# A change to a kernel

A Trainium2 kernel in Tile for eight cores. Each change is traced through the code before it is run; then its result is given, and at the end why.

## The inputs

From the reference program:

~~~python
D_MODEL = 2048
BATCH = 1
SEQ = 512
DEPTH = 1
A_HEAD_DIM = 128
A_WIDTH = D_MODEL // 2
A_HEADS = A_WIDTH // A_HEAD_DIM
A_CHUNK = 64
B_HEAD_DIM = 128
B_WIDTH = D_MODEL // 2
B_HEADS = B_WIDTH // B_HEAD_DIM
Q_BLOCK = 128
D_FF = -(-(8 * D_MODEL) // (3 * 256)) * 256
N_IN = 4 * A_WIDTH + 3 * B_WIDTH + B_HEADS + 2 * D_MODEL
RMS_EPS = 1e-6
kernel_name = "hgrn2_fox_gated_parallel_sandwich_block"
_drawn_inputs = setup_float32
def setup_float32(seed: int = 0) -> dict:
    key = jax.random.key(0)
    ks = jax.random.split(key, 14)
    f32 = jnp.float32
    def dense(k, fan_in, fan_out):
        return jax.random.normal(k, (DEPTH, fan_in, fan_out), f32) * fan_in ** -0.5
    def gain(k, n):
        return 1.0 + 0.02 * jax.random.normal(k, (DEPTH, n), f32)
    return {
        "x": jax.random.normal(ks[0], (BATCH, SEQ, D_MODEL), f32),
        "w_in": dense(ks[1], D_MODEL, N_IN),
        "b_fox_f": 0.1 * jax.random.normal(ks[2], (DEPTH, B_HEADS), f32),
        "hgrn_lb_logits": jax.random.normal(ks[3], (DEPTH + 1, A_WIDTH), f32),
        "hgrn_norm_w": gain(ks[4], A_HEAD_DIM),
        "w_up_a": dense(ks[5], A_WIDTH, D_MODEL),
        "w_up_b": dense(ks[6], B_WIDTH, D_MODEL),
        "w_o": dense(ks[7], D_MODEL, D_MODEL),
        "norm_mix_pre": gain(ks[8], D_MODEL),
        "norm_mix_post": gain(ks[9], D_MODEL),
        "norm_ffn_pre": gain(ks[10], D_MODEL),
        "norm_ffn_post": gain(ks[11], D_MODEL),
        "w_ffn_in": dense(ks[12], D_MODEL, 2 * D_FF),
        "w_ffn_down": dense(ks[13], D_FF, D_MODEL),
    }
def setup_float32(seed=0):
    import zlib
    import numpy as np
    out = dict(_drawn_inputs(seed))
    spreads = {}
    factors = {'b_fox_f': 3.012,
     'hgrn_norm_w': 5.039,
     'norm_mix_post': 3.387,
     'norm_ffn_pre': 3.452,
     'norm_ffn_post': 5.033}
    for name, (base, spread) in spreads.items():
        noise = np.random.default_rng([zlib.crc32(name.encode()), seed]).standard_normal(out[name].shape)
        drawn = base * np.exp(spread * noise) if base else spread * noise
        out[name] = __import__('jax').numpy.asarray(drawn.astype(out[name].dtype))
    for name, factor in factors.items():
        out[name] = (out[name] * factor).astype(out[name].dtype)
    return out
def setup_inputs():
    return {k: jnp.asarray(v).astype(jnp.bfloat16) for k, v in setup_float32(0).items()}
~~~

## The kernel

This version passes the check below. Parts that the changes do not touch are left out, as marked.

~~~python
from contextlib import ExitStack
from concourse import mybir
import concourse.bass as bass
from concourse.masks import make_identity
ALL = ("core_a", "core_b", "hbm")
BF = mybir.dt.bfloat16
F32 = mybir.dt.float32
I32 = mybir.dt.int32
ACT = mybir.ActivationFunctionType
ALU = mybir.AluOpType
AX = mybir.AxisListType
S, D, HD, FF = 512, 2048, 128, 5632
EPS = 1e-6
def input_shard_spec():
    return {
        "x": (None, ALL, None),
        "b_fox_f": (None, ALL),
        "hgrn_lb_logits": (None, ALL),
        "w_up_a": (None, None, ALL),
        "w_up_b": (None, None, ALL),
        "w_o": (None, None, ALL),
        "w_ffn_down": (None, None, ALL),
# ... lines 23 to 26 left out
def kernel(tc, ins, outs):
# ... lines 28 to 30 left out
    V, A, G, T = nc.vector, nc.scalar, nc.gpsimd, nc.tensor
    with tc.sbuf_pool(name="sb", bufs=1) as sb, tc.psum_pool(name="ps", bufs=1) as ps:
        def st(shape, dt, name, tag=None, bufs=1):
            return sb.tile(shape, dt, name=name, tag=tag or name, bufs=bufs)
        cur = [sb]
        def et(shape, dt, name, tag=None, bufs=1):
            return cur[0].tile(shape, dt, name=name, tag=tag or name, bufs=bufs)
        NB = {"mm": 3, "hx": 2, "fx": 2, "up": 1}
        def pt(tag, name, dt=F32):
            return ps.tile([128, 512 if dt == F32 else 1024], dt, name=name, tag=tag, bufs=NB[tag])
# ... lines 41 to 43 left out
        xoS = wof[0:64, D : 2 * D].rearrange("p (r f) -> p r f", r=8)
        nc.sync.dma_start(out=xs, in_=ins["x"][0])
        vecs = st([16, 128], BF, "vecs")
        nc.sync.dma_start(out=vecs[0:16], in_=ins["norm_mix_pre"][0].rearrange("(k p) -> k p", p=128))
        pid = nc.sync.partition_id()
        warm = st([128, 4], F32, "warm")
        V.memset(warm[:], 1.0)
# ... lines 51 to 53 left out
        def wslice(dst, col0, width, parts=1):
            n = 16 // parts
            for k0 in range(0, 16, n):
                nc.sync.dma_start(out=dst[:, k0 : k0 + n], in_=w_in[:, k0 : k0 + n, bass.ds(pid * width + col0, width)])
        pida = nc.scalar.partition_id()
        nc.scalar.dma_start(out=w1[:, :, 0:128], in_=w_in[:, :, bass.ds(pida * 128 + 1024, 128)])
# ... lines 60 to 63 left out
        with nc.allow_non_contiguous_dma(reason="gate columns"):
            nc.sync.dma_start(out=wbm, in_=w_in[:, bass.ds(pid * 2, 2), 7168:7176])
        bf_b = st([128, 1], BF, "bf_b")
        hnw_b = st([128, 1], BF, "hnw_b")
        hnw = st([128, 1], F32, "hnw")
        nc.sync.dma_start(out=w2[:, 0:5, 0:256], in_=w_in[:, 0:5, bass.ds(pid * 256 + 7176, 256)])
        wu = st([128, 2, 8, 256], BF, "wu")
        wpost = st([128, 256], BF, "wpost")
# ... lines 72 to 77 left out
        def gate(src):
            nc.sync.dma_start(out=held[:], in_=src)
        def load_wf(t, k0):
            n_ = t.shape[1]
            for j in range(n_):
                wfk[k0 + j] = t[:, j]
            ks = slice(k0, k0 + n_)
            for lo, n, off in ((0, 704, 0), (768, 640, FF), (704, 64, FF + 640)):
                nc.sync.dma_start(out=t[:, :, lo : lo + n], in_=wfi[:, ks, bass.ds(pid * 704 + off, n)])
        ms = ExitStack()
        ms.enter_context(tc.manual_schedule())
# ... lines 89 to 105 left out
        def xga(k, lo, n):
            return xg0[:, k, lo : lo + n] if k < 2 else xg[:, k // 2, lo : lo + n, k % 2]
        jA, xTm = front[0:64, 0:D], front[:, D : D + 1024].rearrange("p (a t k) -> p a t k", a=8, k=2)
        xT0 = front[:, D : D + 128].rearrange("p (k t) -> p k t", k=2)
        NA = 1120
# ... lines 111 to 113 left out
        G.affine_select(out=tri[:], in_=tri[:], pattern=[[1, 512]], compare_op=ALU.is_ge, fill=0.0, base=0, channel_multiplier=-1)
        G.memset(negm[:], 0.0)
        G.affine_select(out=negm[:], in_=negm[:], pattern=[[-1, 128]], compare_op=ALU.is_ge, fill=-1e30, base=0, channel_multiplier=1)
# ... lines 117 to 121 left out
        A.activation(jA[:, 0:NA], xs[:, 0:NA], ACT.Square, accum_out=sspart[:, 0:1])
        V.tensor_tensor_reduce(jA[:, NA:D], xs[:, NA:D], xs[:, NA:D], 1.0, 0.0, ALU.mult, ALU.add, sspart[:, 1:2])
        sv = st([64, 1], F32, "sv")
        V.tensor_scalar(sv[:], sspart[:, 1:2], D * EPS, None, op0=ALU.add)
        sx = st([64, 1], F32, "sx")
        A.activation(sx[:], sspart[:, 0:1], ACT.Sqrt, bias=sv[:])
# ... lines 128 to 172 left out
        with nc.allow_non_contiguous_dma(reason="lower bound logits"):
            nc.sync.dma_start(out=lbc[:], in_=ins["hgrn_lb_logits"].rearrange("a n -> n a"))
        nc.sync.dma_start(out=w2[:, 5:7, 0:256], in_=w_in[:, 5:7, bass.ds(pid * 256 + 7176, 256)])
        nc.sync.dma_start(out=w2[:, 7:10, 0:256], in_=w_in[:, 7:10, bass.ds(pid * 256 + 7176, 256)])
        wslice(w1[:, :, 128:256], 0, 128, 2)
        nc.sync.dma_start(out=w2[:, 10:16, 0:256], in_=w_in[:, 10:16, bass.ds(pid * 256 + 7176, 256)])
        with nc.allow_non_contiguous_dma(reason="single gate column"):
            nc.sync.dma_start(out=bf_b[:], in_=ins["b_fox_f"][0].partition_broadcast(128))
            nc.sync.dma_start(out=hnw_b[:], in_=ins["hgrn_norm_w"].rearrange("a n -> n a"))
        wslice(w1[:, :, 256:384], 6144, 128, 2)
        wslice(w1[:, :, 644:772], 4096, 128)
# ... lines 184 to 196 left out
        def at(shape, dt, name, tag=None, bufs=1):
            return mb.tile(shape, dt, name=name, tag=tag or name, bufs=bufs)
        h2v = [og[:, 0].rearrange("p i r f -> p (i r f)").rearrange("p (r m f) -> p r m f", r=8, m=2), mg[:, 0]]
        x2 = at([128, 4, 256], F32, "x2")
        with tc.sbuf_pool(name="early", bufs=1) as eb:
            cur[0] = eb
            def hsl(h):
                return slice(256 * h, 256 * h + 256)
            def proj(dst, w, col, h):
                for k in range(16):
                    T.matmul(dst, w[:, k, col : col + 128], xga(k, 256 * h, 256), start=(k == 0), stop=(k == 15))
                    yield
            def gates(h, ab):
                p = pt("mm", "pg")
                pv2 = p[:].rearrange("p (m t) -> p m t", m=2)
                for m in range(2):
                    yield from proj(pv2[:, m], w2, ab * 256 + m * 128, h)
                t_ = at([128, 2, 256], BF, "gth")
                A.activation(t_[:], pv2, ACT.Tanh, scale=0.5)
                V.tensor_scalar(gs_t[:, :, ab, hsl(h)], t_[:], 0.5, 0.5, op0=ALU.mult, op1=ALU.add)
            def gates_m(h, m):
                p = pt("mm" if h == 0 else ("up", "fx")[m], "pgm")
                yield from proj(p[:, 0:256], w2, m * 128, h)
                t_ = at([128, 256], BF, "gth")
                A.activation(t_[:], p[:, 0:256], ACT.Tanh, scale=0.5)
                V.tensor_scalar(gs_t[:, m, 0, hsl(h)], t_[:], 0.5, 0.5, op0=ALU.mult, op1=ALU.add)
            fTs, qds, K0s, Q0s, ths = {}, {}, {}, {}, {}
            def proj_f(h):
                p = pt("mm" if h == 0 else "fx", "pf")
                yield from proj(p[:, 0:256], w1, 0, h)
                th = et([128, 256], F32, "th", tag="sc", bufs=2)
                A.activation(th[:], p[:, 0:256], ACT.Tanh, scale=0.5)
                fT = et([128, 256], F32, "fT", bufs=2)
                V.tensor_scalar(fT[:], th[:], hom[:], hop[:], op0=ALU.mult, op1=ALU.add)
                K0 = et([128, 256], BF, f"K0{h}", tag=f"K{h}", bufs=3)
                V.tensor_scalar(K0[:], th[:], nhom[:], hom[:], op0=ALU.mult, op1=ALU.add)
                fTs[h], K0s[h] = fT, K0
            def proj_q(h):
                p = pt("mm", "pq")
                yield from proj(p[:, 0:256], w1, 128, h)
                qd = et([128, 256], BF, "qd", bufs=2)
                A.copy(qd[:], p[:, 0:256])
                Q0 = et([128, 256], BF, f"Q0{h}", tag=f"Q{h}", bufs=3)
                V.tensor_tensor(Q0[:], p[:, 0:256], fTs[h][:], op=ALU.mult)
                qds[h], Q0s[h] = qd, Q0
# ... lines 242 to 244 left out
            def tok(c, p, lo, n):
                for k in range(16):
                    T.matmul(p[:, 0:n], xga(k, 128 * c, 128), w1[:, k, lo : lo + n], start=(k == 0), stop=(k == 15))
                    yield
            def proj_v(c):
                p = pt("mm", "pv")
                yield from tok(c, p, 256, 129)
                A.copy(vb[:, c], p[:, 0:128])
                if c == 0:
                    V.tensor_copy(bfx[:], bf_b[:])
                    V.tensor_scalar(hnw[:], hnw_b[:], 0.5 * float(HD) ** 0.5, None, op0=ALU.mult)
                V.tensor_scalar(zf[:, c : c + 1], p[:, 128:129], bfx[:], None, op0=ALU.add)
            def proj_tok(c):
                p = pt("mm", "ptok")
                yield from tok(c, p, 388, 256)
                tg = et([128, 128], F32, "tg")
                A.activation(tg[:], p[:, 128:256], ACT.Tanh, scale=0.5)
                V.tensor_copy(vi[:, c], p[:, 0:128])
                V.scalar_tensor_tensor(sg[:, c], tg[:], 1.0, p[:, 128:256], op0=ALU.add, op1=ALU.mult)
            def proj_bq(h):
                p = pt("mm", "pbq")
                yield from proj(p[:, 0:256], w1, 644, h)
                A.mul(bq[:, hsl(h)], p[:, 0:256], HD ** -0.5)
            def proj_bk(h):
                p2 = pt("mm", "pbk")
                yield from proj(p2[:, 0:256], w1, 772, h)
                A.copy(bk[:, hsl(h)], p2[:, 0:256])
# ... lines 272 to 274 left out
            def hgrn_levels(h, LV, hook=lambda: None):
# ... lines 276 to 281 left out
                def small(l, kl, ql):
                    for c in range(2):
                        for j in range(4):
                            o = c * 128 + j * 32
                            T.matmul(pdv[32 * j : 32 * j + 32, l, c, :], kl[:, o : o + 32], ql[:, o : o + 32], start=True, stop=True)
                K, Q = [K0s[h]], [Q0s[h]]
                tot = fTs[h]
                small(5, K[0], qds[h])
                for l in range(8):
# ... lines 291 to 308 left out
                    B = 1 << l
                    n2 = 256 // (2 * B)
                    tv = tot[:].rearrange("p (n two) -> p n two", two=2)
                    def halves(t):
                        return t[:].rearrange("p (n two b) -> p n two b", two=2, b=B)
                    if l < 7 or h == 1:
                        Qn = et([128, 256], BF, f"Q{l + 1}{h}", tag=f"Q{h}", bufs=3)
                        q0, q1 = halves(Q[l]), halves(Qn)
                        V.tensor_tensor(q1[:, :, 1, :], q0[:, :, 1, :], tv[:, :, 0:1].to_broadcast([128, n2, B]), op=ALU.mult)
                        G.tensor_copy(q1[:, :, 0, :], q0[:, :, 0, :])
                        Q.append(Qn)
                    if l < 7 or h == 0:
                        Kn = et([128, 256], BF, f"K{l + 1}{h}", tag=f"K{h}", bufs=3)
                        k0, k1 = halves(K[l]), halves(Kn)
# ... lines 323 to 332 left out
                def merge():
                    dm = et([128, 6, 2, 32], BF, "dm")
                    V.tensor_tensor(dm[:], pdv, masks[:].unsqueeze(2).to_broadcast([128, 6, 2, 32]), op=ALU.mult)
                    dsum = et([128, 2, 32], F32, "dsum")
                    V.tensor_reduce(dsum[:], dm[:].rearrange("p l c t -> p c t l"), axis=AX.X, op=ALU.add)
                    for i in range(2):
                        V.tensor_copy(sD[64 * i : 64 * i + 32, c0, 64 * i + 32 : 64 * i + 64], pm5[64 * i : 64 * i + 32])
                    for j in range(4):
                        G.tensor_copy(sD[32 * j : 32 * j + 32, c0, 32 * j : 32 * j + 32], dsum[32 * j : 32 * j + 32])
# ... lines 342 to 355 left out
            def hgrn_out1(h):
# ... lines 357 to 368 left out
                for c2 in range(2):
                    jk = et([128, 128], BF, "jk", bufs=2)
                    A.activation(jk[:], poa[:, c2 * 128 : c2 * 128 + 128], ACT.Square, accum_out=ssa[:, c2 : c2 + 1])
                V.tensor_scalar(ssa[:], ssa[:], HD * EPS, None, op0=ALU.add)
                ra = et([128, 2], F32, "ra")
                G.tensor_tensor(ra[:], ssa[:], mhalf[:, 0:2], op=ALU.pow)
                oaps[h] = (poa, ra)
            def hgrn_norm(h):
                poa, ra = oaps[h]
                oa = et([128, 2, 128], BF, "oa")
                for c2 in range(2):
                    V.scalar_tensor_tensor(oa[:, c2], poa[:, c2 * 128 : c2 * 128 + 128], ra[:, c2 : c2 + 1], sg[:, 2 * h + c2], op0=ALU.mult, op1=ALU.mult)
                oaps[h] = oa
            def hgrn_out2(h):
                oa = oaps[h]
                tpo = pt("hx", "tpo", BF)
                for c2 in range(2):
                    T.transpose(tpo[:, c2 * 128 : c2 * 128 + 128], oa[:, c2], ident[:])
                oaT = et([128, 256], BF, f"oaT{h}", tag="oaT")
                V.tensor_scalar(oaT[:], tpo[:, 0:256], hnw[:], None, op0=ALU.mult)
                oaTs[h] = oaT
# ... lines 390 to 393 left out
            def fox_tiles():
                if not once:
                    once["cum"] = et([128, S], F32, "cum")
                    once["lfb"] = et([128, 2, 4, 128], BF, "lfb")
                return once["cum"], once["lfb"]
            lzs = {}
            def fox_gate1(h):
                c0 = slice(2 * h, 2 * h + 2)
                az = et([128, 2], F32, "az")
                A.activation(az[:], zf[:, c0], ACT.Abs)
                ez = et([128, 2], F32, "ez")
                A.activation(ez[:], az[:], ACT.Exp, scale=-1.0)
                lz = et([128, 2], F32, "lz")
                A.activation(lz[:], ez[:], ACT.Ln, bias=1.0)
                lzs[h] = lz
            def fox_gate2(h):
                c0 = slice(2 * h, 2 * h + 2)
                lz = lzs[h]
                cum, lfb = fox_tiles()
                lf = et([128, 2], F32, "lf")
                V.scalar_tensor_tensor(lf[:], zf[:, c0], 0.0, lz[:], op0=ALU.min, op1=ALU.subtract)
                lfh = et([128, 2], BF, "lfh")
                V.tensor_copy(lfh[:], lf[:])
                lfl = et([128, 2], F32, "lfl")
                V.tensor_tensor(lfl[:], lf[:], lfh[:], op=ALU.subtract)
                V.tensor_copy(lfb[:, 0, c0], lfh[:].unsqueeze(2).to_broadcast([128, 2, 128]))
                V.tensor_copy(lfb[:, 1, c0], lfl[:].unsqueeze(2).to_broadcast([128, 2, 128]))
            def fox_cum(h):
                cum, lfb = fox_tiles()
                pc = pt("fx", "pc")
                for j in range(2):
                    for e in range(2):
                        T.matmul(pc[:, 128 * j : 256], lfb[:, e, 2 * h + j], tri[:, 0 : 256 - 128 * j], start=(j == 0 and e == 0), stop=(j == 1 and e == 1))
                if h == 0:
                    V.tensor_copy(cum[:, hsl(h)], pc[:, 0:256])
                else:
                    V.tensor_scalar(cum[:, hsl(h)], pc[:, 0:256], cum[:, 255:256], None, op0=ALU.add)
            pTs = {}
            def fox_attn(h, n1, n2, n3):
                fox_sm(h, n1, n2, n3)
                fox_pv(h)
# ... lines 435 to 471 left out
            def fox_pv(h):
                nj = 2 * h + 2
                pT = pTs[h]
                pob = pt("fx", "pob")
                for j in range(nj):
                    lo = 128 if j == nj - 1 else 0
                    T.matmul(pob[:, lo:256], vb[:, j], pT[:, j, lo:256], start=(j == 0), stop=(j == nj - 1))
                obT = et([128, 256], BF, f"obT{h}", tag="obT")
                A.copy(obT[:], pob[:, 0:256])
                obTs[h] = obT
            mTs = {}
            parts = [at([128, 2, 4], F32, f"part{h}") for h in range(2)]
            def up_both(h):
# ... lines 485 to 487 left out
                for a, m in ((a0, 0), (a0, 1), (1 - a0, 0), (1 - a0, 1)):
                    if a == a0:
                        pus[m] = pt(("up", "fx")[m], "pu")[:].rearrange("p (a t) -> p a t", a=2)
                    for r in range(8):
                        T.matmul(pus[m][:, a], wu[:, a, r, m * 128 : m * 128 + 128], og[:, h, a, r, :], start=(r == 0), stop=(r == 7))
                        yield
                    m12 = m12 or at([128, 2, 256], F32, "m12")
                    if a == a0:
                        V.tensor_tensor(m12[:, m], pus[m][:, a], gs_t[:, m, a, hsl(h)], op=ALU.mult)
                    else:
                        V.tensor_tensor(pus[m][:, a], pus[m][:, a], gs_t[:, m, a, hsl(h)], op=ALU.mult)
                        V.tensor_tensor(mT[:, m], m12[:, m], pus[m][:, a], op=ALU.add)
            def send_m(h, sem):
                inc = cc.remote_dma_broadcast_einops(mg[:, h], mTs[h][:], remote_sem=sem, repeat="R p m f -> S p R m f")
                cc.wait_inc(sem, inc, acquire=[mg[:, h]])
            def out_proj(h, c2):
# ... lines 504 to 506 left out
                for r in range(8):
                    for m in range(2):
                        T.matmul(po[:, 0:256], mg[:, h, r, m, c2 * 128 : c2 * 128 + 128], wo[:, 2 * r + m, :], start=(r == 0 and m == 0), stop=(r == 7 and m == 1))
                        yield
                j1 = at([128, 256], BF, "j1", tag="jA", bufs=2)
                A.activation(j1[:], po[:, 0:256], ACT.Square, scale=RH, accum_out=part[:, c2, 0:1])
                V.tensor_tensor(x2[:, c], po[:, 0:256], wpost[:], op=ALU.mult)
                j2 = at([128, 256], BF, "j2", tag="jV")
                V.tensor_tensor_reduce(j2[:], x2[:, c], xo[:, c], 1.0, 0.0, ALU.mult, ALU.add, part[:, c2, 1:2])
                j3 = at([128, 256], BF, "j3", tag="jA", bufs=2)
                A.activation(j3[:], x2[:, c], ACT.Square, scale=RH, accum_out=part[:, c2, 2:3])
                V.tensor_scalar(part[:, c2, 0:1], part[:, c2, 0:1], D * EPS / 16, None, op0=ALU.add)
            def send_ar(h, sem):
                inc = cc.remote_dma_broadcast_einops(arG[:, h], parts[h][:].rearrange("p a b -> p (a b)"), remote_sem=sem, repeat="R p f -> S p R f")
                cc.wait_inc(sem, inc, acquire=[arG[:, h]])
            h2Ts = {}
            RH = 0.5 ** 0.5
            r2s = {}
            r1s, sms, h2ss = {}, {}, {}
            def norm2_r1(h):
                sm = at([128, 2, 4], F32, f"sm{h}")
                V.tensor_reduce(sm[:].rearrange("p a b -> p (a b)"), arG[:, h].rearrange("p r f -> p f r"), axis=AX.X, op=ALU.add)
                r1 = at([128, 2], F32, f"r1{h}")
                G.tensor_tensor(r1[:], sm[:, :, 0], mhalf[:, 0:2], op=ALU.pow)
                r1s[h], sms[h] = r1, sm
            def norm2_r2(h):
                sm, r1 = sms[h], r1s[h]
                u1 = at([128, 2], F32, f"u1{h}")
                for i in (1, 3):
                    for c2 in range(2):
                        V.scalar_tensor_tensor(u1[:, c2 : c2 + 1], sm[:, c2, 2:3] if i == 1 else u1[:, c2 : c2 + 1], r1[:, c2 : c2 + 1], sm[:, c2, i : i + 1], op0=ALU.mult, op1=ALU.add)
                V.tensor_scalar(u1[:], u1[:], 0.0, D * EPS / 2, op0=ALU.max, op1=ALU.add)
                r2 = at([128, 2], F32, f"r2{h}")
                G.tensor_tensor(r2[:], u1[:], mhalf[:, 0:2], op=ALU.pow)
                r2s[h] = r2
            def norm2_h(h):
                r1, r2 = r1s[h], r2s[h]
                h2ss[h] = []
                for c2 in range(2):
                    c = 2 * h + c2
                    V.scalar_tensor_tensor(x2[:, c], x2[:, c], r1[:, c2 : c2 + 1], xo[:, c], op0=ALU.mult, op1=ALU.add)
                for c2 in range(2):
                    h2 = at([128, 256], BF, "h2", bufs=2)
                    V.scalar_tensor_tensor(h2[:], x2[:, 2 * h + c2], r2[:, c2 : c2 + 1], wpre[:], op0=ALU.mult, op1=ALU.mult)
                    h2ss[h].append(h2)
# ... lines 552 to 564 left out
            def send_h2(h, sem):
                inc = cc.remote_dma_broadcast_einops(h2v[h], h2Ts[h][:], remote_sem=sem, repeat="R p m f -> S p R m f")
                cc.wait_inc(sem, inc, acquire=[h2v[h]])
            def send_o(h, i, sem):
                t = (oaTs, obTs)[i][h]
                inc = cc.remote_dma_broadcast_einops(og[:, h, i], t[:], remote_sem=sem, repeat="R p f -> S p R f")
                cc.wait_inc(sem, inc, acquire=[og[:, h, i]])
            done = set()
            def stream(*items):
                for name, g in items:
                    yield from g
                    done.add(name)
            dense = [None]
            def fill(n):
                for _ in range(n):
                    if next(dense[0], 0) == 0:
                        return
            def until(name):
                while name not in done:
                    if next(dense[0], 0) == 0:
                        return
            def run(g):
                for _ in g:
                    pass
            def take(g, n):
                for _ in range(n):
                    next(g)
                    yield
            def out_both(h):
                yield from out_proj(h, 0)
                yield from out_proj(h, 1)
            lbd = st([128, 1], F32, "lbd")
            V.tensor_tensor(lbd[:], lbc[:, 0:1], lbc[:, 1:2], op=ALU.subtract)
            lbt = st([128, 1], F32, "lbt")
            A.activation(lbt[:], lbd[:], ACT.Tanh, scale=0.5)
            hop = st([128, 1], F32, "hop")
            V.tensor_scalar(hop[:], lbt[:], 0.25, 0.75, op0=ALU.mult, op1=ALU.add)
            hom = st([128, 1], F32, "hom")
            V.tensor_scalar(hom[:], lbt[:], -0.25, 0.25, op0=ALU.mult, op1=ALU.add)
            nhom = st([128, 1], F32, "nhom")
            V.tensor_scalar(nhom[:], hom[:], -1.0, None, op0=ALU.mult)
# ... lines 606 to 630 left out
            def hookx():
# ... lines 632 to 637 left out
                for i in range(2):
                    nc.sync.dma_start(out=wu[:, 0, 4 * i : 4 * i + 4], in_=ins["w_up_a"][0].rearrange("(r p) c -> p r c", p=128)[:, 4 * i : 4 * i + 4])
                for i in range(2):
                    nc.sync.dma_start(out=wu[:, 1, 4 * i : 4 * i + 4], in_=ins["w_up_b"][0].rearrange("(r p) c -> p r c", p=128)[:, 4 * i : 4 * i + 4])
                for i in range(2):
                    nc.sync.dma_start(out=xo[64 * i : 64 * i + 64], in_=xoS[:, i::2])
                with nc.allow_non_contiguous_dma(reason="small vectors"):
                    nc.sync.dma_start(out=wpost[:], in_=ins["norm_mix_post"][0].partition_broadcast(128))
                    nc.sync.dma_start(out=wpre[:], in_=ins["norm_ffn_pre"][0].partition_broadcast(128))
                    nc.sync.dma_start(out=wfpost[:], in_=ins["norm_ffn_post"][0].partition_broadcast(128))
                for i in range(2):
                    nc.sync.dma_start(out=wo[:, 8 * i : 8 * i + 8], in_=ins["w_o"][0].rearrange("(r p) c -> p r c", p=128)[:, 8 * i : 8 * i + 8])
            hgrn_levels(0, (4, 5, 8, 6, 6, 6, 10, 6), hookx)
            gl = [0]
            def hook0():
                gl[0] += 1
                if gl[0] == 3:
                    until("v1")
                    fox_gate1(0)
                    A.activation(warm[:], mhalf[:], ACT.Exp)
                if gl[0] == 6:
                    fox_gate2(0)
# ... lines 660 to 662 left out
            until("b0")
            fox_cum(0)
            fill(4)
            def mid0():
                until("t1")
                fill(9)
                hgrn_out1(0)
            fox_sm(0, 5, 9, 5, mid0)
            hgrn_norm(0)
            fox_pv(0)
            send_o(0, 1, cc.sems[1])
            fill(5)
            hgrn_out2(0)
            send_o(0, 0, cc.sems[0])
            merge1()
            for w_ in (wpost, wpre, wfpost):
                V.tensor_scalar(w_[:], w_[:], 32.0, None, op0=ALU.mult)
            gate(oaTs[0][0:1, 0:8])
            load_wf(wf0[:, 0:1], 0)
            load_wf(wf0[:, 1:4], 1)
            wf1 = st([128, 4, 1408], BF, "wf1")
            until("up0")
            send_m(0, cc.sems[2])
            for c in range(4):
                j5 = at([128, 256], BF, "j5", tag="jA", bufs=2)
                A.activation(j5[:], xo[:, c], ACT.Square, scale=RH, accum_out=parts[c // 2][:, c % 2, 3:4])
            gate(mTs[0][0:1, 1, 0:8])
            load_wf(wf1[:, 0:2], 4)
            load_wf(wf1[:, 2:4], 6)
            wf2 = st([128, 6, 1408], BF, "wf2")
            load_wf(wf2[:, 0:2], 8)
            until("t3")
            fill(6)
            hgrn_out1(1)
            hgrn_norm(1)
            fox_gate1(1)
            fill(17)
            hgrn_out2(1)
            until("wo")
            fox_gate2(1)
            send_ar(0, cc.sems[3])
            gate(parts[0][0:1, 1, 0:4].bitcast(BF))
            load_wf(wf2[:, 2:4], 10)
            b1.close()
            b2 = ExitStack()
            cc = b2.enter_context(tc.collective(replica_groups=groups, shared_outs=[og[:, 1], mg[:, 1], arG[:, 1], h2v[0], h2v[1]], sems=6, stream="b"))
            send_o(1, 0, cc.sems[0])
            until("bq1")
            fill(6)
            norm2_r1(0)
            fox_cum(1)
            norm2_r2(0)
            fill(8)
            norm2_h(0)
            until("b1")
            w1b = st([128, 14400], BF, "w1b", tag="W1")
            fill(13)
            norm2_t(0)
            send_h2(0, cc.sems[1])
            gate(h2Ts[0][0:1, 0, 0:8])
            load_wf(wf2[:, 4:6], 12)
            fox_attn(1, 3, 10, 5)
            send_o(1, 1, cc.sems[2])
            gate(obTs[1][0:1, 0:8])
            load_wf(w1b[:, 0:2816].rearrange("p (k n) -> p k n", k=2), 14)
            until("u1")
        with tc.sbuf_pool(name="late", bufs=1, reuse_waits="tile") as lb:
            cur[0] = lb
            wdA = lb.tile([128, 32, 256], BF, name="wdA", tag="wdA", bufs=1)
            wdB = w1b[:, 11136:14208].rearrange("p (n c) -> p n c", n=12)
            ac0 = st([128, 28, 256], BF, "ac0", tag="C")
            ac1 = st([128, 28, 256], BF, "ac1", tag="W2")
            acm = [og[:, 1].rearrange("p i r f -> p (i r) f"), mg[:, 1].rearrange("p r m f -> p (r m) f")]
            fogt = [w1b[:, 2816 + 4160 * i : 6976 + 4160 * i].bitcast(F32).rearrange("p (c r f) -> p c r f", c=2, r=8) for i in range(2)]
            x2g = [st([128, 2, 8, 256], BF, "x2g0", tag="wu"), st([128, 2, 8, 256], BF, "x2g1", tag="wo")]
            grp = [(ac0[:, 0:24], acm[0], ac0[:, 24:28]), (ac1[:, 0:24], acm[1], ac1[:, 24:28])]
            def act_tile(h, n):
                if n < 24:
                    return grp[h][0][:, n]
                if n < 40:
                    return grp[h][1][:, n - 24]
                return grp[h][2][:, n - 40]
            sends, flushing = [], [False]
            def send(f):
                if flushing[0]:
                    f()
                else:
                    sends.append(f)
            def ffn(h):
                acts = et([128, 5, 256], BF, f"acts{h}")
                actm = et([64, 256], BF, f"actm{h}")
                def ffn_mm(p, col):
                    for k in range(16):
                        T.matmul(p, wfk[k][:, col : col + 128], h2v[h][:, k // 2, k % 2, :], start=(k == 0), stop=(k == 15))
                        yield
                def glu(dst, gt, up_, n):
                    tuu = at([128, 2, 256], F32, "tuu", tag="m12")
                    tt, uu = tuu[:, 0], tuu[:, 1]
                    A.activation(tt[0:n], gt, ACT.Tanh, scale=0.5)
                    V.scalar_tensor_tensor(uu[0:n], tt[0:n], 1.0, gt, op0=ALU.add, op1=ALU.mult)
                    V.scalar_tensor_tensor(dst, uu[0:n], 0.5, up_, op0=ALU.mult, op1=ALU.mult)
                def send_mixed():
                    sem = cc.sems[4 * h]
                    inc = cc.remote_dma_broadcast_einops(grp[h][2], actm[:], remote_sem=sem, repeat="R (j p) f -> S (R p) j f", sizes={"j": 4})
                    cc.wait_inc(sem, inc, acquire=[grp[h][2]])
                def send_acts(q):
                    def f():
                        lo, hi = ((0, 3), (3, 5))[q]
                        o = grp[h][q]
                        sem = cc.sems[4 * h + 1 + q]
                        inc = cc.remote_dma_broadcast_einops(o.rearrange("p (i r) f -> p i r f", r=8), acts[:, lo:hi], remote_sem=sem, repeat="R p i f -> S p i R f")
                        cc.wait_inc(sem, inc, acquire=[o])
                    return f
                def send_x2():
                    sem = cc.sems[4 * h + 3]
                    x2b = at([128, 2, 256], BF, "x2b", tag="mT", bufs=2)
                    A.copy(x2b[:], x2[:, 2 * h : 2 * h + 2])
                    inc = cc.remote_dma_broadcast_einops(x2g[h][:], x2b[:], remote_sem=sem, repeat="R p c f -> S p c R f")
                    cc.wait_inc(sem, inc, acquire=[x2g[h][:]])
                p = pt("mm", "pgu")
                lead = None
                mixed = ffn_mm(p[:, 0:256], 640)
                if h == 0:
                    yield from take(mixed, 12)
                    p0 = pt("mm", "pgu")
                    lead = ffn_mm(p0[:, 0:256], 0)
                    yield from take(lead, 12)
                yield from mixed
                glu(actm[:], p[0:64, 0:256], p[64:128, 0:256], 64)
                todo = [send_mixed]
                for i in range(5):
                    if i == 0 and lead:
                        p = p0
                        yield from lead
                    else:
                        p = pt("mm", "pgu")
                        yield from ffn_mm(p[:, 0:256], i * 128)
                    for f in todo:
                        send(f)
                    todo = []
                    yield from ffn_mm(p[:, 256:512], 768 + i * 128)
                    glu(acts[:, i], p[:, 0:256], p[:, 256:512], 128)
                    todo += {0: [], 1: [], 2: [send_acts(0)], 3: [send_x2], 4: [send_acts(1)]}[i]
                left[h] = todo
            left = {}
            dense[0] = stream(("A", ffn(0)))
            fill(26)
            run(u1g)
            fill(8)
            send_m(1, cc.sems[3])
            fill(37)
            run(out_both(1))
            fill(12)
            send_ar(1, cc.sems[4])
            fill(24)
            norm2_r1(1)
            norm2_r2(1)
            norm2_h(1)
            fill(26)
            norm2_t(1)
            fill(4)
            send_h2(1, cc.sems[5])
            b2.close()
            gate(h2Ts[1][0:1, 0, 0:8])
            wdv = ins["w_ffn_down"][0].rearrange("(r q) c -> r q c", r=8)
            wd5 = wdA[:].rearrange("p (i r) c -> p i r c", r=8)
            for r in range(8):
                nc.sync.dma_start(out=wdB[16 * r : 16 * r + 16, 8:12, :], in_=wdv[r, 640:704].rearrange("(j p) c -> p j c", p=16))
            for r in range(8):
                nc.sync.dma_start(out=wd5[:, :, r, :], in_=wdv[r, 0:512].rearrange("(i p) c -> p i c", p=128))
            nc.sync.dma_start(out=wdB[:, 0:8, :], in_=wdv[:, 512:640].rearrange("r p c -> p r c"))
            with tc.collective(replica_groups=groups, shared_outs=[ac0[:], ac1[:], acm[0], acm[1], x2g[0][:], x2g[1][:], fogt[0], fogt[1]], sems=13, stream="c") as cc:
                for f in sends:
                    f()
                flushing[0] = True
                until("A")
                dense[0] = stream(("B", ffn(1)))
                fill(6)
                for f in left[0]:
                    f()
                until("B")
                A.activation(warm[:], ones8[:, 0:4], ACT.Sqrt)
                yot = [st([128, 2, 8, 256], BF, f"yo{i}", tag=f"wf{i}") for i in range(2)]
                yts = st([128, 4, 4, 256], BF, "yts", tag="wf2")
                ov = out[0].rearrange("(c p) d -> c p d", p=128)
                fms = {}
                cuts = ((0, 192, 64, ((0, 128, 0), (128, 192, 65))), (192, 256, 129, ((192, 256, 97),)))
                def tail1(c, j, p):
                    lo, hi, sc, runs = cuts[j]
                    if j == 0:
                        fms[c] = et([128, 130], F32, "fw", bufs=2)
                    fm = fms[c]
                    j4 = et([128, 256], BF, "j4", bufs=2)
                    A.activation(j4[:, 0 : hi - lo], p, ACT.Square, scale=RH, accum_out=fm[:, sc : sc + 1])
                    for a, b, d in runs:
                        V.tensor_tensor(fm[:, d : d + (b - a) // 2].bitcast(BF), p[:, a - lo : b - lo], wfpost[:, a:b], op=ALU.mult)
                def send_f(c, lo, hi, sem):
                    fg = fogt[c // 2][:, c % 2, :, lo:hi]
                    inc = cc.remote_dma_broadcast_einops(fg, fms[c][:, lo:hi], remote_sem=sem, repeat="R p f -> S p R f")
                    cc.wait_inc(sem, inc, acquire=[fg])
                rfs = {}
                def tail_r(c):
                    fg = fogt[c // 2][:, c % 2]
                    fs = et([128, 1], F32, "fs", bufs=2)
                    js = et([128, 16], F32, "js", bufs=2)
                    if c < 3:
                        jv, sums, ones = js[:, 0:8], fg[:, :, 64], ones8[:, 0:8]
                    else:
                        jv, ones = (t[:].rearrange("p (r a) -> p r a", a=2) for t in (js, ones8))
                        sums = fg.rearrange("p r (a f) -> p r a f", a=2)[:, :, :, 64]
                    V.tensor_tensor_reduce(jv, sums, ones, 1.0, D * EPS / 2, ALU.mult, ALU.add, fs[:])
                    sq = et([128, 1], F32, "sq", bufs=2)
                    A.activation(sq[:], fs[:], ACT.Sqrt)
                    rf = et([128, 1], F32, "rf", bufs=2)
                    V.reciprocal(rf[:], sq[:])
                    rfs[c] = rf
                def tail2(c, late=None):
                    h, c2 = c // 2, c % 2
                    def halves(t):
                        return t.rearrange("p r (a f) -> p r a f", a=2)
                    fg = halves(fogt[h][:, c2])[:, :, :, 0:64].bitcast(BF)
                    yo, xg_, yt, rf = yot[h][:, c2], halves(x2g[h][:, c2]), halves(yts[:, c]), rfs[c]
                    yv = halves(yo)
                    def store(q, lo, hi):
                        if late is not None and q is not None:
                            late.append(lambda: store(None, lo, hi))
                            return
                        if c < 3:
                            q = nc.sync
                        (q or nc.sync).dma_start(out=ov[c, :, 256 * lo : 256 * hi], in_=yo[:, lo:hi].rearrange("p r f -> p (r f)"))
                    G.tensor_scalar(yv[:, 5], fg[:, 5], rf[:], None, op0=ALU.mult)
                    G.tensor_tensor(yv[:, 5], yv[:, 5], xg_[:, 5], op=ALU.add)
                    A.activation(yt[:, 0:2], fg[:, 3:5], ACT.Copy, scale=rf[:])
                    V.tensor_scalar(yv[:, 0:3], fg[:, 0:3], rf[:], None, op0=ALU.mult)
                    V.tensor_tensor(yv[:, 0:3], yv[:, 0:3], xg_[:, 0:3], op=ALU.add)
                    if c < 3:
                        store(nc.sync, 0, 2)
                        store(nc.sync, 2, 3)
                    else:
                        store(nc.sync, 0, 3)
                    def rest():
                        A.activation(yt[:, 2:4], fg[:, 6:8], ACT.Copy, scale=rf[:])
                        V.tensor_tensor(yv[:, 3:5], yt[:, 0:2], xg_[:, 3:5], op=ALU.add)
                        store(late is None and nc.scalar or None, 3, 5)
                        V.tensor_tensor(yv[:, 6:8], yt[:, 2:4], xg_[:, 6:8], op=ALU.add)
                        store(late is None and nc.sync or None, 5, 8)
                    rest() if late is None else late.append(rest)
                order = [*range(40, 44), *range(0, 40)]
                def down(c, lo, hi):
                    p = pt("mm", "pdn")
                    for i, n in enumerate(order):
                        w = wdA[:, n] if n < 32 else wdB[:, n - 32]
                        T.matmul(p[:, 0 : hi - lo], act_tile(c // 2, n)[:, c % 2 * 128 : c % 2 * 128 + 128], w[:, lo:hi], start=(i == 0), stop=(i == 43))
                        yield p
                for c in range(3):
                    for i, p in enumerate(down(c, 0, 256)):
                        if c == 0 and i == 5:
                            for f in left[1]:
                                f()
                        if c and i == 28:
                            tail_r(c - 1)
                        if c and i == 30:
                            tail2(c - 1)
                    fm = fms[c] = et([128, 130], F32, "fw", bufs=2)
                    j4 = et([128, 256], BF, "j4", bufs=2)
                    A.activation(j4[:], p[:, 0:256], ACT.Square, scale=RH, accum_out=fm[:, 64:65])
                    V.tensor_tensor(fm[:].rearrange("p (a f) -> p a f", a=2)[:, :, 0:64].bitcast(BF), p[:, 0:256].rearrange("p (a f) -> p a f", a=2), wfpost[:].rearrange("p (a f) -> p a f", a=2), op=ALU.mult)
                    send_f(c, 0, 129, cc.sems[8 + c])
                for j in range(2):
                    lo, hi = cuts[j][0:2]
                    for p in down(3, lo, hi):
                        pass
                    if j == 0:
                        tail_r(2)
                    tail1(3, j, p[:, 0 : hi - lo])
                    send_f(3, 97 * j, 97 + 33 * j, cc.sems[11 + j])
                    if j == 0:
                        late = []
                        tail2(2, late)
                gate(fms[3][0:1, 126:130].bitcast(BF))
                for f in late:
                    f()
                tail_r(3)
                tail2(3)
        mid.close()
        ms.close()
~~~

## The check

Each version is built for the chip and then run in the instruction-level simulator with its race detector on. The run must end, and the outputs must be finite and agree with the reference within bounds. A version can fail by a data race, a semaphore race, a deadlock, NaN or inf, wrong values, a read of memory that it has not written, or a refusal by the build. The simulator fills memory that was never written with NaN and refuses most reads of bytes that still belong to an earlier tile. Tile gives a tile its slot at its first write; tiles of one tag take their slots in the order in which the code first writes them, while other ready work may be reordered; a deadlock over slots is found when the kernel is built. The race detector takes semaphore waits and drains, with what follows from them, as order. Queue order serves between TensorE's matmuls and transposes, except in the row-tile case below; on another engine it does not order a compute instruction's write after an earlier compute instruction's read, whatever the distance. It also counts as data races, when nothing orders them, two engines on one PSUM bank and 32-partition quadrant, reads included; two matmuls from different row tiles of one tiling mode into one bank and quadrant; and two Pool instructions in which different Q7 cores both read or both write the same 16 partitions, the cores being counted from each operand's start partition. A wait on an engine's compute instruction covers its earlier compute instructions. Most reads of SBUF or PSUM bytes last written under another tensor's name are refused, padding included.

## Change 1, to the kernel above

~~~diff
--- before.py
+++ after.py
@@ -860,7 +860,7 @@
                     fg = fogt[c // 2][:, c % 2, :, lo:hi]
                     inc = cc.remote_dma_broadcast_einops(fg, fms[c][:, lo:hi], remote_sem=sem, repeat="R p f -> S p R f")
                     cc.wait_inc(sem, inc, acquire=[fg])
-                rfs = {}
+                rfs, sqs = {}, {}
                 def tail_r(c):
                     fg = fogt[c // 2][:, c % 2]
                     fs = et([128, 1], F32, "fs", bufs=2)
@@ -875,13 +875,14 @@
                     A.activation(sq[:], fs[:], ACT.Sqrt)
                     rf = et([128, 1], F32, "rf", bufs=2)
                     V.reciprocal(rf[:], sq[:])
-                    rfs[c] = rf
+                    rfs[c], sqs[c] = rf, sq
                 def tail2(c, late=None):
                     h, c2 = c // 2, c % 2
                     def halves(t):
                         return t.rearrange("p r (a f) -> p r a f", a=2)
                     fg = halves(fogt[h][:, c2])[:, :, :, 0:64].bitcast(BF)
                     yo, xg_, yt, rf = yot[h][:, c2], halves(x2g[h][:, c2]), halves(yts[:, c]), rfs[c]
+                    sq = sqs[c]
                     yv = halves(yo)
                     def store(q, lo, hi):
                         if late is not None and q is not None:
@@ -890,22 +891,22 @@
                         if c < 3:
                             q = nc.sync
                         (q or nc.sync).dma_start(out=ov[c, :, 256 * lo : 256 * hi], in_=yo[:, lo:hi].rearrange("p r f -> p (r f)"))
-                    G.tensor_scalar(yv[:, 5], fg[:, 5], rf[:], None, op0=ALU.mult)
-                    G.tensor_tensor(yv[:, 5], yv[:, 5], xg_[:, 5], op=ALU.add)
-                    A.activation(yt[:, 0:2], fg[:, 3:5], ACT.Copy, scale=rf[:])
-                    V.tensor_scalar(yv[:, 0:3], fg[:, 0:3], rf[:], None, op0=ALU.mult)
-                    V.tensor_tensor(yv[:, 0:3], yv[:, 0:3], xg_[:, 0:3], op=ALU.add)
+                    G.tensor_scalar(yv[:, 6], fg[:, 6], sq[:], None, op0=ALU.divide)
+                    G.tensor_tensor(yv[:, 6], yv[:, 6], xg_[:, 6], op=ALU.add)
+                    A.activation(yt[:, 0:2], fg[:, 4:6], ACT.Copy, scale=rf[:])
+                    V.tensor_scalar(yv[:, 0:4], fg[:, 0:4], sq[:], None, op0=ALU.divide)
+                    V.tensor_tensor(yv[:, 0:4], yv[:, 0:4], xg_[:, 0:4], op=ALU.add)
                     if c < 3:
                         store(nc.sync, 0, 2)
-                        store(nc.sync, 2, 3)
+                        store(nc.sync, 2, 4)
                     else:
-                        store(nc.sync, 0, 3)
+                        store(nc.sync, 0, 4)
                     def rest():
-                        A.activation(yt[:, 2:4], fg[:, 6:8], ACT.Copy, scale=rf[:])
-                        V.tensor_tensor(yv[:, 3:5], yt[:, 0:2], xg_[:, 3:5], op=ALU.add)
-                        store(late is None and nc.scalar or None, 3, 5)
-                        V.tensor_tensor(yv[:, 6:8], yt[:, 2:4], xg_[:, 6:8], op=ALU.add)
-                        store(late is None and nc.sync or None, 5, 8)
+                        A.activation(yt[:, 2], fg[:, 7], ACT.Copy, scale=rf[:])
+                        V.tensor_tensor(yv[:, 4:6], yt[:, 0:2], xg_[:, 4:6], op=ALU.add)
+                        store(late is None and nc.scalar or None, 4, 6)
+                        V.tensor_tensor(yv[:, 7], yt[:, 2], xg_[:, 7], op=ALU.add)
+                        store(late is None and nc.sync or None, 6, 8)
                     rest() if late is None else late.append(rest)
                 order = [*range(40, 44), *range(0, 40)]
                 def down(c, lo, hi):
~~~

### Trace

1. The hunks, in the diff's order.
   - `rfs, sqs = {}, {}`: a second Python dict. It touches no memory.
   - `rfs[c], sqs[c] = rf, sq`: keeps the handle of tile `sq`, [128,1] F32, tag `sq`, bufs=2, in the late pool.
   - `sq = sqs[c]` in `tail2`: picks up the handle.
   - Pool pair: row 5 becomes row 6, scalar `rf` becomes `sq`, and `mult` becomes `divide`.
   - First ACT copy: source `fg[:, 3:5]` becomes `fg[:, 4:6]`, still into `yt[:, 0:2]`.
   - VectorE pair: rows 0:3 become 0:4, with `divide` by `sq`.
   - Early stores: (2,3) becomes (2,4), and for c=3 (0,3) becomes (0,4).
   - `rest`: ACT copy of `fg[:, 7]` into `yt[:, 2]`; adds on rows 4:6 and row 7; stores (4,6) and (6,8).
   - No PSUM bank, semaphore or pool tag is altered.

2. Row coverage: is each of the eight rows of `yo` covered once, with its addend, before its store?
   - Rows 0..3: V divide, then V add of `xg_[:, 0:4]`.
   - Rows 4..5: ACT into `yt[:, 0:2]` from `fg[:, 4:6]`, then V add with `xg_[:, 4:6]`.
   - Row 6: Pool divide, then Pool add of `xg_[:, 6]`.
   - Row 7: ACT into `yt[:, 2]` from `fg[:, 7]`, then V add with `xg_[:, 7]`.
   - Stores for c<3: (0,2), (2,4), (4,6), (6,8), covering columns 0..512..1024..1536..2048. For c=3: (0,4), (4,6), (6,8).
   - Each row is covered exactly once, and none is stored twice or left out.

3. Does the traced issue order put each store after its writers? Row 6's Pool instructions come at the head of `tail2`, and row 7's V add directly precedes `store(..., 6, 8)`. That store reads bytes from two engines, Pool and VectorE. Formerly store (5,8) likewise joined Pool's row 5 and V's rows 6:8. Both writes are traced before the DMA, and Tile derives the read-after-write waits from the tile accesses. The store therefore waits for both.

4. Shapes. `fg` is `fogt[h][:, c2]`, [128,8,130] F32, split as a=2, f=65, cut to 0:64 and viewed as bf16: [128,8,2,128]. `yv` is [128,8,2,128], since `yo` is [128,8,256]. `yt` comes from `yts[:, c]`, [128,4,256], giving [128,4,2,128].
   - `yt[:, 2]` is [128,2,128], and `fg[:, 7]`, `yv[:, 7]` and `xg_[:, 7]` are the same.
   - `yv[:, 0:4]` and `fg[:, 0:4]` are [128,4,2,128]; the dimension count is that of the old 0:3.
   - Largest row index is 7 of 8, and largest `yt` index is 2 of 4. `yt[:, 3]` is now never written, and no line reads it.

5. Values: is the quotient the right way round? `tail_r` has `A.activation(sq[:], fs[:], ACT.Sqrt)` and `V.reciprocal(rf[:], sq[:])`, so rf = 1/sq. Old: fg·rf. New: `tensor_scalar(out, fg, sq, None, op0=ALU.divide)`, with the tensor as first operand and the scalar as second, as in `mult` or `add` by a scalar. No reverse flag is set, so fg/sq equals the old product up to rounding. The radicand carries the D·EPS/2 term that enters as the seed of the reduction in `tail_r`, so `sq` is positive and a zero divisor does not occur.

6. Is `divide` with a [P,1] pointer scalar legal on VectorE and Pool? For VectorE, the Trainium skill's page "VectorE: DVE Perf Modes" describes hardware iterative-divide ALU operations behind Reciprocal, and says a scalar operand may be an immediate or a [P,1] operand read per partition at its own dtype. `sq` is F32 in SBUF, as `rf` was. For Pool, the operands are SBUF only, and the printed kernel already gives Pool `tensor_tensor` with `ALU.pow`. For the exact pair "tensor_scalar with divide" on either engine the Trainium skill does not say. No printed line refuses it, but this point stays open as a residual risk of refusal.

7. Lifetime of `sq` across its two slots. The order of calls is:
   - c=1: at i=28 `tail_r(0)` (slot 0), at i=30 `tail2(0)`.
   - c=2: `tail_r(1)` (slot 1), `tail2(1)`.
   - c=3, j=0: `tail_r(2)` writes a new `sq`, taking slot 0 back from `sq` of c=0.
   - then `tail2(2, late)`, the `late` list, `tail_r(3)` (slot 1 from c=1), `tail2(3)`.

   Does any read of `sqs[0]` come after `tail_r(2)`? The two reads, Pool's and V's, both stand in the body of `tail2(0)`, already traced. `rest` reads `rf` only. For c=2 the deferred `rest` runs in `for f in late`, before `tail_r(3)`; it reads `rfs[2]`, whose slot would be wanted again only by a fifth tile. Nothing reads an `sq` whose slot has passed on.

8. Could the longer life of `sq` cause a slot deadlock or a race? The ACT write in `tail_r(2)` must now wait for the Pool and V reads of `tail2(0)`. Those depend on `sq` of c=0, on the arrival of `fogt[0]`, and on the slot of `yot[0]`, none of which depends on `tail_r(2)`. All are traced earlier, so the wait points backward only. Tile generates the release from all accessors, new readers included, so a write from another engine is waited for and not left to queue order.

9. Hand-over of `sq`. Previously only VectorE read it, in `reciprocal`. Now Pool and VectorE read it directly after ACT's write. Both are cross-engine reads of a tile that ACT wrote under the same name, so each is a tracked dependency. Pool no longer waits for `reciprocal`, but it no longer reads `rf` either. ACT still reads `rf` and still depends on `V.reciprocal`.

10. New neighbours on Pool: `tensor_scalar` writes `yv[:, 6]` and `tensor_tensor` then reads and rewrites it. Both operands start at partition 0, so each Q7 core meets only the 16 partitions it wrote itself; no different core shares them. The V write of rows 0:4 and Pool's row 6 are disjoint, whereas an overlap would have needed row 6 in V's range. V's 4:6 ends before row 6, and V's single row is 7.

11. First writes of shared-tag tiles: `yot[h]` (tags `wf0`, `wf1`) is still first written by Pool's `tensor_scalar`, and `yts` (tag `wf2`) by ACT's copy into `yt[:, 0:2]`. The former holders are weights whose last matmuls end at `until("B")`. The row within the tile changes, not the tile or the writer.

12. The deferred stores of c=2: `store(nc.sync, 0, 2)` and `store(nc.sync, 2, 4)` append lambdas, then `rest` is appended. In the loop each lambda calls `store(None, ...)`, which does not append again, and `rest` passes `None` because `late` is not None. The list does not grow while it is iterated, so (0,2), (2,4), (4,6) and (6,8) all go out.

13. Weighing. Rows, shapes, slots and waits all close on printed lines. The riskiest new access is Pool's and V's direct read of `sq` beyond `tail_r`; the calling order, with `tail2(0)` and `tail2(1)` traced before the slots come round again, closes it. What remains is whether the builder admits `divide` in `tensor_scalar` on both engines, which no line contradicts. The forecast is a pass, with a refusal as the main alternative.

Verdict before the run: it passes the check (chance of passing: 83 in 100).

### Result

The version was refused by the build.

~~~text
AssertionError: tensor_scalar on nc.gpsimd: op0=divide and op1=bypass must each be one of bypass, add, subtract, mult, max, min, is_equal, is_gt, is_ge, is_le, is_lt, the Pool engine's TENSOR_SCALAR op set (neuron-cc: NCC_IXCG966 "Instruction engine check failed (Pool)"; a bit-vector op pair is a Vector-engine-only form there, NCC_IBIR766). not_equal and the bit-vector ops run on nc.vector.tensor_scalar; divide, pow, mod and abs_max on neither engine's tensor_scalar
~~~

## Trying a fix

The message names `nc.gpsimd`: `tensor_scalar` with op0=divide lies outside the Pool engine's op set, and it adds that divide belongs to neither engine's `tensor_scalar`. Step 6 left this open but forecast a pass. The line is `G.tensor_scalar(yv[:, 6], fg[:, 6], sq[:], None, op0=ALU.divide)`, met first in `tail2`; the VectorE line on rows 0:4 makes the same slip and would be refused next. A repair has to supply the same scaling with an allowed op. `tail_r` already makes rf = 1/sq, so `mult` by `rf` serves both lines. A `tensor_tensor` divide with a broadcast `sq` would rest on a form that no printed line uses. The new split of the rows stays.

~~~diff
--- before.py
+++ after.py
@@ -892,8 +892,8 @@
                             q = nc.sync
                         (q or nc.sync).dma_start(out=ov[c, :, 256 * lo : 256 * hi], in_=yo[:, lo:hi].rearrange("p r f -> p (r f)"))
-                    G.tensor_scalar(yv[:, 6], fg[:, 6], sq[:], None, op0=ALU.divide)
+                    G.tensor_scalar(yv[:, 6], fg[:, 6], rf[:], None, op0=ALU.mult)
                     G.tensor_tensor(yv[:, 6], yv[:, 6], xg_[:, 6], op=ALU.add)
                     A.activation(yt[:, 0:2], fg[:, 4:6], ACT.Copy, scale=rf[:])
-                    V.tensor_scalar(yv[:, 0:4], fg[:, 0:4], sq[:], None, op0=ALU.divide)
+                    V.tensor_scalar(yv[:, 0:4], fg[:, 0:4], rf[:], None, op0=ALU.mult)
                     V.tensor_tensor(yv[:, 0:4], yv[:, 0:4], xg_[:, 0:4], op=ALU.add)
                     if c < 3:
~~~

`mult` by `rf` is the form that passed on both engines before the change, and it is in the listed Pool set. The eight rows remain covered once each by rows 0:4, 4:6, 6 and 7, and every store follows its writers. `sq` keeps only its old reader; the `sqs` handle is unused Python. The remaining risk is a fault in the new row split that the refusal hid, such as the single-row copy of row 7; it looks small. Chance of passing: 95 in 100.

The patched version passed the check.

The run confirms that `mult` by `rf[:]` builds and that the new row split passes; the patched version was not run on a chip. The patch cures the fault. It gives up the direct division by `sq`: Pool and VectorE wait for `V.reciprocal` again. The two lines were tested together, and no run reached the VectorE refusal alone. `sqs` now serves nothing: `sq = sqs[c]` could go, and the two lines it shares with `rfs` could return to `rfs = {}` and `rfs[c] = rf`. The paragraph before the patch credits step 6 with the forecast of a pass; step 6 only left the point open, and the forecast stands in step 13.

## Why change 1 failed

The deciding rule comes from the build's message: an ALU operation has to be in the set of the very instruction on the very engine that carries it, and a division is in that set for `tensor_scalar` on neither Pool nor VectorE. Before the change both lines multiplied by the reciprocal that `tail_r` had already formed, and that operation is admitted, so the question did not arise.

On a chip. The build refuses this version, so no program exists and nothing reaches a chip.

The trace in hindsight. Step 6 went wrong. It asked whether `divide` is legal on both engines, then argued from neighbours: "the printed kernel already gives Pool `tensor_tensor` with `ALU.pow`". That is a different instruction; by the message pow is refused in `tensor_scalar` on either engine. The divide steps behind VectorE's Reciprocal likewise show nothing about `tensor_scalar`.

The printed code held a warning. Every printed `tensor_scalar` of the kernel before the change uses add, mult or max, while pow appears only in `G.tensor_tensor`, as in `G.tensor_tensor(ra[:], ssa[:], mhalf[:, 0:2], op=ALU.pow)`, with a tile of exponents as second tensor. The quotient in `tail2` was formed by `V.reciprocal(rf[:], sq[:])` and then a multiply.

Step 13 named refusal as the main alternative yet weighed it too low, treating "which no line contradicts" as support.

Step 5's arithmetic stands but concerns an instruction that could not be built. Steps 2 to 4 and 12, on rows, shapes and stores, hold: the patched version keeps those rows and passes. Steps 7 to 9, on the longer life of `sq`, no longer matter, since the patched version keeps the handle in `sqs` but no instruction of `tail2` reads the tile.

To carry over. When a change gives an instruction a new ALU operation, check that operation against the set of that exact instruction on that engine; its use in `tensor_tensor` does not show that `tensor_scalar` accepts it.
